# A change to a kernel

A Trainium2 kernel in raw Bass. Each change is traced through the code before it is run; then its result is given, and at the end why.

## The inputs

From the reference program:

~~~python
D_MODEL = 1024
BATCH = 1
SEQ = 512
DEPTH = 1
DEC_BATCH = 8
DEC_SEQ = 4
PAST_LEN = 256
PAGE_SIZE = 128
HEAD_DIM = 64
N_HEADS_FOX = 8
N_HEADS_DIL = 8
W_FOX = N_HEADS_FOX * HEAD_DIM
W_DIL = N_HEADS_DIL * HEAD_DIM
D_MIX = W_FOX + W_DIL
N_IN = 3 * W_FOX + 3 * W_DIL + N_HEADS_FOX
DIL_CONFIGS = ((128, 1), (512, 4), (2048, 16))
MAX_WINDOW = 2048
Q_BLOCK = 128
N_BUCKETS = 32
MAX_DISTANCE = 2048
N_KEYS = 128
N_EXPERTS = N_KEYS * N_KEYS
PEER_HEADS = 8
PEER_TOPK = 16
D_QUERY = 256
PEER_BLOCK = 256
RMS_EPS = 1e-6
FORGET_BIAS_INIT = 3.0
kernel_name = "hymba_fox_dilated_peer_step"
_drawn_inputs = setup_inputs
def setup_inputs(seed: int = 0) -> dict:
    key = jax.random.key(seed)
    ks = jax.random.split(key, 24)
    f32 = jnp.float32
    n_pages = PAST_LEN // PAGE_SIZE
    n_used = DEC_BATCH * n_pages
    n_pool = n_used + max(1, n_used // 4)
    win_buf = min(MAX_WINDOW, PAST_LEN)
    def nrm(k, shape, scale):
        return jax.random.normal(k, shape, f32) * scale
    return {
        "x_prompt": nrm(ks[0], (BATCH, SEQ, D_MODEL), 1.0),
        "x_sample": nrm(ks[1], (DEC_BATCH, DEC_SEQ, D_MODEL), 1.0),
        "cache_k_fox": nrm(ks[2], (DEPTH, n_pool, PAGE_SIZE, N_HEADS_FOX, HEAD_DIM), 1.0),
        "cache_v_fox": nrm(ks[3], (DEPTH, n_pool, PAGE_SIZE, N_HEADS_FOX, HEAD_DIM), 1.0),
        "cache_logf_fox": jax.nn.log_sigmoid(FORGET_BIAS_INIT + nrm(ks[4], (DEPTH, n_pool, PAGE_SIZE, N_HEADS_FOX), 1.0)),
        "cache_k_win": nrm(ks[5], (DEPTH, DEC_BATCH, win_buf, N_HEADS_DIL, HEAD_DIM), 1.0),
        "cache_v_win": nrm(ks[6], (DEPTH, DEC_BATCH, win_buf, N_HEADS_DIL, HEAD_DIM), 1.0),
        "page_table": jax.random.permutation(ks[7], n_pool)[:n_used].reshape(DEC_BATCH, n_pages).astype(jnp.int32),
        "g_attn": 1.0 + nrm(ks[8], (DEPTH, D_MODEL), 0.02),
        "w_in": nrm(ks[9], (DEPTH, D_MODEL, N_IN), D_MODEL ** -0.5),
        "b_fgate": FORGET_BIAS_INIT + nrm(ks[10], (DEPTH, N_HEADS_FOX), 0.1),
        "g_out_fox": 1.0 + nrm(ks[11], (DEPTH, W_FOX), 0.02),
        "g_out_dil": 1.0 + nrm(ks[12], (DEPTH, W_DIL), 0.02),
        "w_out": nrm(ks[13], (DEPTH, D_MIX, D_MODEL), D_MIX ** -0.5),
        "rel_bias": nrm(ks[14], (N_BUCKETS, N_HEADS_DIL), 0.5),
        "g_ffn": 1.0 + nrm(ks[15], (DEPTH, D_MODEL), 0.02),
        "w_query": nrm(ks[16], (DEPTH, D_MODEL, PEER_HEADS * D_QUERY), D_MODEL ** -0.5),
        "sub_keys": nrm(ks[17], (DEPTH, 2, N_KEYS, D_QUERY // 2), (D_QUERY // 2) ** -0.5),
        "u_experts": nrm(ks[18], (DEPTH, N_EXPERTS, D_MODEL), D_MODEL ** -0.5),
        "v_experts": nrm(ks[19], (DEPTH, N_EXPERTS, D_MODEL), (PEER_HEADS * PEER_TOPK) ** -0.5),
        "g_final": 1.0 + nrm(ks[20], (D_MODEL,), 0.02),
    }
def setup_inputs(seed=0):
    import zlib
    import numpy as np
    out = dict(_drawn_inputs(seed))
    spreads = {}
    factors = {'g_out_fox': 16.925, 'g_out_dil': 17.678, 'g_ffn': 30.288, 'g_final': 8.715}
    for name, (base, spread) in spreads.items():
        noise = np.random.default_rng([zlib.crc32(name.encode()), seed]).standard_normal(out[name].shape)
        drawn = base * np.exp(spread * noise) if base else spread * noise
        out[name] = jnp.asarray(drawn.astype(out[name].dtype))
    for name, factor in factors.items():
        out[name] = (out[name] * factor).astype(out[name].dtype)
    return out
~~~

## The kernel

This version passes the check below. Parts that the changes do not touch are left out, as marked.

~~~python
import math
import numpy as np
import concourse.bass as bass
from concourse import mybir
from contextlib import ExitStack
F32 = mybir.dt.float32
F32R = mybir.dt.float32r
U32 = mybir.dt.uint32
BF16 = mybir.dt.bfloat16
ACT = mybir.ActivationFunctionType
ALU = mybir.AluOpType
AX = mybir.AxisListType
P = 128
D = 1024
KD = D // P
SEQ, DEC_B, DEC_S, PAST = 512, 8, 4, 256
PAGE = 128
NS = DEC_B * DEC_S
NT = SEQ + NS
TT = SEQ // P + 1
NTP = TT * P
# ... lines 22 to 31 left out
TD = SEQ - P
# ... lines 33 to 39 left out
SR = NSLOT // SG
ROW = SG + 1
def rows(t):
    return P if t < TT - 1 else NS
def build(nc, A, O):
    ctx = ExitStack()
    persistent = ExitStack()
    def sem(name):
        return ctx.enter_context(nc.semaphore(name))
    def sb(stack, name, shape, dt=F32, side="left"):
        return stack.enter_context(nc.sbuf_tensor(name, shape, dt, side=side))
    def ps(stack, name, shape):
        return stack.enter_context(nc.psum_tensor(name, shape, F32))
# ... lines 53 to 58 left out
    with ctx:
# ... lines 60 to 65 left out
        mid_hi = sb(persistent, "mid_hi", [P, KD, NT], F32R)
        mid_lo = sb(persistent, "mid_lo", [P, KD, NT], F32R)
        mstat = sb(persistent, "mstat", [P, TT, 2])
        rows_done = sem("rows_done")
        tiles_done = sem("tiles_done")
        passed = sem("passed")
        brief_sems, late_sems = [], []
        def brief(name):
            brief_sems.append(nc.alloc_semaphore(name=name))
            return brief_sems[-1]
        def late_sem(name):
            late_sems.append(nc.alloc_semaphore(name=name))
            return late_sems[-1]
# ... lines 79 to 103 stand in the diff
            def clear(dve):
                nc.vector.memset(stat[:], 1.0).then_inc(cleared, 1)
            def mean(dve, g):
                a, b = GROUPS[g]
                dve.wait_ge(squared, b)
                nc.vector.tensor_scalar(stat[:, a:b], stat[:, a:b], 1.0 / D, EPS, ALU.mult, ALU.add).then_inc(meaned, 1)
            def invert(dve, g):
# ... lines 111 to 125 stand in the diff
                                        hi[:, k0:k0 + 4, t * P:t * P + r].bitcast(F32), ALU.subtract).then_inc(split_lo, 1)
            def first_group(dve):
                mean(dve, 0)
                invert(dve, 0)
            def scaled_rows(dve):
                row(dve, 0)
                row(dve, 1)
                mean(dve, 1)
                half_split_lo(dve, 0)
                half_split_lo(dve, 1)
                invert(dve, 1)
                for t in range(2, TT):
                    row(dve, t)
                    half_split_lo(dve, 2 * t - 2)
# ... lines 140 to 150 stand in the diff
                        for k in range(4):
                            d = (n % 2 * 4 + k) * P
# ... lines 153 to 159 stand in the diff
                count[0] += 1
                ins.then_inc(chain, 1)
                dve.wait_ge(chain, count[0])
            link(nc.vector.reciprocal(root, root))
            link(nc.vector.tensor_tensor(tmp, root, root, ALU.mult))
            link(nc.vector.tensor_tensor(tmp, tmp, x, ALU.mult))
            link(nc.vector.tensor_scalar(tmp, tmp, -0.5, 1.5, ALU.mult, ALU.add))
            return nc.vector.tensor_tensor(x, root, tmp, ALU.mult)
        def mm3(out, a_hi, a_lo, b_hi, b_lo, first, last):
            nc.tensor.matmul(out, a_hi, b_hi, start=first, stop=False)
            nc.tensor.matmul(out, a_hi, b_lo, start=False, stop=False)
            return nc.tensor.matmul(out, a_lo, b_hi, start=False, stop=last)
        def token_rows_product(st, tag, xhi, xlo, w, wld, w_dram, widths, evacuate, acc):
            w_tiles = len(widths)
            whi = sb(st, tag + "_whi", [P, 2, KD, max(widths)], F32R)
            wlo = sb(st, tag + "_wlo", [P, 2, KD, max(widths)], F32R)
            hi_done, lo_done, mm_done, out_done = (brief(f"{tag}_{n}") for n in ("hi_done", "lo_done", "mm_done", "out_done"))
            def on_sync(sp):
                for chunk in range(2, w_tiles):
                    sp.wait_ge(lo_done, chunk - 1)
                    sp.dma_start(w[:, chunk % 2, :, :widths[chunk]], w_dram[chunk]).then_inc(wld[chunk % 2], 16)
            def on_scalar(act, chunks=range(w_tiles)):
                for chunk in chunks:
                    act.wait_ge(wld[chunk % 2], 16 * (chunk // 2 + 1))
                    if chunk >= 2:
                        act.wait_ge(mm_done, (chunk - 1) * TT)
                    u, n = chunk % 2, widths[chunk]
                    nc.scalar.activation(whi[:, u, :, :n], w[:, u, :, :n], ACT.Copy).then_inc(hi_done, 1)
            def split_lo(dve, chunk):
                dve.wait_ge(hi_done, chunk + 1)
                u, n = chunk % 2, widths[chunk]
                nc.vector.tensor_tensor(wlo[:, u, :, :n], w[:, u, :, :n], whi[:, u, :, :n].bitcast(F32),
                                        ALU.subtract).then_inc(lo_done, 1)
            def first_on_vector(dve):
                dve.sem_inc(out_done, TT)
# ... lines 195 to 220 left out
        xhi = sb(proj, "xhi", [P, KD, NTP], F32R)
        xlo = sb(proj, "xlo", [P, KD, NTP], F32R)
# ... lines 223 to 226 left out
        with ExitStack() as st:
            x_in = sb(st, "x_in", [P, TT, D])
            gain = sb(st, "a_gain", [P, D])
            sq = sb(st, "a_sq", [P, D])
            xr = sb(st, "a_rows", [P, 2, D])
            stat, root, rtmp = (sb(st, "a_" + n, [P, TT]) for n in ("stat", "root", "rtmp"))
# ... lines 233 to 236 left out
            tp = [ps(st, f"a_tp{i}", [P, 4, P]) for i in range(3)]
            x_ld = [brief(f"x_ld{t}") for t in range(TT)]
            t_ld, t_clr, t_mm, t_ev, gain_ld, ident_ld = (brief("t_" + n) for n in ("ld", "clr", "mm", "ev", "gain", "ident"))
            n_sems = [brief("a_" + n) for n in NORM_SEMS]
            block = st.enter_context(nc.Block())
            @block.sync
            def _(sp):
# ... lines 244 to 247 left out
                sp.dma_start(gain[:], A["g_attn_row"].broadcast_to([P, D])).then_inc(gain_ld, 16)
# ... lines 249 to 257 left out
            @block.gpsimd
            def _(pool):
                nc.gpsimd.memset(xhi[:, :, NT:].bitcast(F32), 0.0)
                nc.gpsimd.memset(xlo[:, :, NT:].bitcast(F32), 0.0)
            def source(t):
# ... lines 263 to 269 stand in the diff
                    act.wait_ge(x_ld[t], 16)
                norm["statistics"](act, arrived)
                norm["split_hi"](act)
            @block.vector
            def _(dve):
                nc.vector.memset(relw[:], 0.0).then_inc(t_clr, 1)
                norm["clear"](dve)
                def gain_here():
                    dve.wait_ge(gain_ld, 16)
                def rows_of_bias():
                    dve.wait_ge(t_mm, 2)
                    nc.vector.tensor_scalar(brow[:, :SEQ], bp[:, :SEQ], SCALE8, None, ALU.mult).then_inc(t_ev, 1)
                    nc.vector.tensor_scalar(brow[:, SEQ:], bp[:, SEQ:], SCALE8, None, ALU.mult).then_inc(t_ev, 1)
                norm["first_group"](dve)
# ... lines 284 to 287 left out
            def _(pe):
                pe.wait_ge(ident_ld, 16)
                norm["turn"](pe, range(1))
                pe.wait_ge(t_ld, 48)
                nc.tensor.matmul(bp[:, :SEQ], relw[:], onehot[:, :SEQ], start=True, stop=True).then_inc(t_mm, 1)
                nc.tensor.matmul(bp[:, SEQ:], relw[:], onehot[:, SEQ:], start=True, stop=True).then_inc(t_mm, 1)
                norm["turn"](pe, range(1, TT))
# ... lines 295 to 304 left out
        with ExitStack() as st:
            w = w_qk
            whi = sb(st, "pwhi", [P, 2, KD, P], F32R)
            wlo = sb(st, "pwlo", [P, 2, KD, P], F32R)
# ... lines 309 to 313 left out
            hi_done, lo_done, mm_done, ev_done, kt_done, kn_done, k_out = (
# ... lines 315 to 327 left out
            def project_on_scalar(act):
                act.sem_inc(ev_done, 2)
                def split(m, u):
                    act.wait_ge(wld[u], 16 * m + 16)
                    act.wait_ge(mm_done, 2 * m + u + 1)
                    nc.scalar.activation(whi[:, u], w[:, u], ACT.Copy).then_inc(hi_done, 1)
                def turn(m, last):
# ... lines 335 to 364 left out
            def project_on_vector(dve):
# ... lines 366 to 368 left out
                def split(m, u):
                    dve.wait_ge(hi_done, 2 * m + u + 1)
                    nc.vector.tensor_tensor(wlo[:, u], w[:, u], whi[:, u].bitcast(F32), ALU.subtract).then_inc(lo_done, 1)
                def turn(m, last):
                    if last:
                        v_split_first(dve)
                    else:
                        split(m + 1, 0)
                    dve.wait_ge(ev_done, 2 * m + 4)
                    nc.vector.tensor_copy(qkT[:, 2 * m + 1, :], kz[:]).then_inc(kcopied, 1)
                    if not last:
                        split(m + 1, 1)
                        keep_k(dve, m)
# ... lines 382 to 739 left out
            def _(sp):
                project_on_sync(sp)
                values_on_sync(sp)
                attend_on_sync(sp)
            @block.gpsimd
            def _(pool):
                project_on_gpsimd(pool)
                attend_on_gpsimd(pool)
            @block.scalar
            def _(act):
                project_on_scalar(act)
                values_on_scalar(act)
                attend_on_scalar(act)
            @block.tensor
            def _(pe):
                project_on_tensor(pe)
                values_on_tensor(pe)
                attend_on_tensor(pe)
            @block.vector
            def _(dve):
                project_on_vector(dve)
                values_on_vector(dve)
                attend_on_vector(dve)
# ... lines 763 to 766 left out
        with ExitStack() as st:
# ... lines 768 to 791 left out
            def _(pool):
                nc.gpsimd.memset(qd[1][:], 0.0).then_inc(s["clear"], 1)
                pool.wait_ge(s["clear"], 3)
                spread_queries(1)
            @block.sync
            def _(sp):
                for u in range(2):
                    sp.dma_start(w_out[:, u], A["w_out"][u]).then_inc(w_out_loaded[u], 16)
                sp.dma_start(hmask[:], A["head_mask"]).then_inc(s["consts"], 16)
                sp.dma_start(sel[:], A["row_select"]).then_inc(s["consts"], 16)
                for b in range(DEC_B):
                    sp.wait_ge(s["s_mm"], b // GB + 1)
                    sp.dma_start(kc[:, b], A["k_win"][b]).then_inc(kwin[b // GB], 16)
                for b in range(DEC_B):
                    sp.wait_ge(s["pv"], b // GB + 1)
                    sp.dma_start(vc[:, b], A["v_win"][b].rearrange("(i p) n -> p i n", p=P)).then_inc(vwin[b // GB], 16)
# ... lines 808 to 815 left out
                nc.vector.tensor_copy(mstat[:, 0:TT - 1], stats.rearrange("p (t k) -> p t k", k=2)).then_inc(s["stat"], 1)
# ... lines 817 to 856 left out
                nc.vector.tensor_tensor(full_s[:], turned_o, gO[:].unsqueeze(2).broadcast_to([P, KD, NS]), ALU.mult).then_inc(s["turn"], 1)
# ... lines 858 to 860 left out
            def _(act):
                for i in range(4):
# ... lines 863 to 865 left out
                    nc.scalar.activation(E[:, i % 2], L[:, i % 2], ACT.Exp, bias=negm[:, i:i + 1], scale=-1.0,
                                         accum_out=den[:, i:i + 1]).then_inc(s["e"], 1)
# ... lines 868 to 871 left out
                for kind in range(2):
                    act.wait_ge(s["oev"], kind + 1)
                    nc.scalar.activation(sq_s[:], o_s[:, kind * 512:(kind + 1) * 512], ACT.Square,
                                         accum_out=mstat[:NS, TT - 1, kind:kind + 1]).then_inc(s["stat"], 1)
# ... lines 876 to 879 left out
            def _(pe):
# ... lines 881 to 937 left out
                last.then_inc(s["turn"], 1)
# ... lines 939 to 951 left out
        x2r = sb(tables, "x2r", [P, 2, D])
        query = ExitStack()
        x2hi, x2lo = mid_hi, mid_lo
        UR = 4
        uw = sb(query, "uw", [P, UR, KD, P])
        uhi = sb(query, "uhi", [P, 2, KD, P], F32R)
        ulo = sb(query, "ulo", [P, 2, KD, P], F32R)
        ge = sb(query, "gelu_out", [P, 2, TD])
        iota = sb(query, "iota", [P, P])
        pick = ExitStack()
# ... lines 962 to 964 left out
        slotT = sb(pick, "slotT", [P, 3, TD])
        early = ExitStack()
        w_q = sb(early, "qw", [P, 2, KD, P])
        keys = sb(early, "keys", [P, 2, NK])
        w_q_loaded = [sem(f"q_wld{u}") for u in range(2)]
        keys_loaded = sem("q_c")
        q_hi = sb(early, "qwhi", [P, 2, KD, P], F32R)
# ... lines 972 to 977 stand in the diff
            gain = sb(st, "f_gain", [P, D])
            whi = sb(st, "po_whi", [P, 2, KD, CW], F32R)
            wlo = sb(st, "po_wlo", [P, 2, KD, CW], F32R)
            partial = sb(st, "po_partial", [P, 2, CW])
            mroot, mtmp = (sb(st, "m_" + n, [P, TT, 2]) for n in ("root", "tmp"))
# ... lines 983 to 989 stand in the diff
            f_sems = [late_sem("f_" + n) for n in NORM_SEMS]
            block = st.enter_context(nc.Block())
            def source(t):
# ... lines 993 to 999 stand in the diff
                sp.dma_start(h[:NS, TT - 1, :], A["x_sample"]).then_inc(h_loaded, 16)
                sp.dma_start(gain[:], A["g_ffn_row"].broadcast_to([P, D])).then_inc(gain_ld, 16)
                for chunk in range(2, CHUNKS):
                    sp.wait_ge(lo_done, chunk - 1)
                    sp.dma_start(w_out[:, chunk % 2], A["w_out"][chunk]).then_inc(w_out_loaded[chunk % 2], 16)
                for u in range(2):
                    sp.dma_start(w_q[:, u], A["w_query"][u]).then_inc(w_q_loaded[u], 16)
                sp.dma_start(keys[:], A["sub_keys"]).then_inc(keys_loaded, 16)
                for r in range(UR):
                    sp.dma_start(uw[:, r], A["u_experts"][r]).then_inc(u_load[r], 16)
            @block.scalar
            def _(act):
                def split(chunk):
                    act.wait_ge(w_out_loaded[chunk % 2], 16 * (chunk // 2 + 1))
                    if chunk >= 2:
                        act.wait_ge(mm_done, (chunk - 1) * TT)
                    nc.scalar.activation(whi[:, chunk % 2], w_out[:, chunk % 2], ACT.Copy).then_inc(hi_done, 1)
                split(0)
                split(1)
                act.wait_ge(m_mean, 1)
                nc.scalar.activation(mroot[:], mstat[:], ACT.Sqrt).then_inc(m_root, 1)
                split(2)
                split(3)
# ... lines 1023 to 1047 stand in the diff
                split(0)
                split(1)
                dve.wait_ge(m_root, 1)
# ... lines 1051 to 1124 stand in the diff
        def hidden_gelu(act, m, i, store=True):
            act.wait_ge(h_mm, m + 3)
            act.wait_ge(ge_stored[i], (m - i) * 8 + 16)
            nc.scalar.activation(ge[:, i], hp[i][:, :TD], ACT.Gelu).then_inc(gelu_done, 1)
            if not store:
                return
            act.wait_ge(gelu_done, m + 3)
            act.dma_start(gelu_dram[:, bass.ds(m, 1)].rearrange("p i t -> p (i t)"), ge[:, i]).then_inc(ge_stored[i], 16)
        RT = 4
        QX, GX = 16, 8
        MIX = QX - 3
        NI = NCH // 2
        GTI = (NK - RT * NH - QX - GX) // NI
        G0 = RT * NH + QX
        assert G0 + GTI * NI + GX == NK and GTI % 2 == 0 and QX % 2 == 0 and GX % 2 == 0 and RT % 2 == 0
        table_prep = sem("table_prep")
        table_spread = sem("table_spread")
# ... lines 1142 to 1145 left out
        gathered = [sem(f"gathered{b}") for b in range(LOOK)]
# ... lines 1147 to 1151 left out
        TAIL = FIRST_DOTS + IN_TURNS
        assert PAIR_ROWS == LOOK and 0 < LAST_DOTS <= 3 * (GX - 3)
        names = ("tr", "trev", "cut", "oh", "dist", "first", "mm", "ev", "x2p", "tab", "dot", "act")
        gs = {n: sem("g_" + n) for n in names}
        u_table, v_table = A["u_rows"], A["v_experts"].rearrange("n p d -> (n p) d")
        def request(pool, n):
            row, b = divmod(n, ROW)
# ... lines 1159 to 1171 left out
        def last_fetch(pool, t):
            row, b = divmod(TAIL + t, ROW)
# ... lines 1174 to 1182 left out
        with ExitStack() as st:
            w = w_q
            whi, wlo = q_hi, q_lo
# ... lines 1186 to 1205 left out
            with ExitStack() as scores:
                zp = ps(scores, "qzp", [P, 2, SEQ])
                sp_ = ps(scores, "qsp", [P, 8, NK])
            gate = ExitStack()
            gp = [ps(gate, f"ggp{i}", [P, 4, P]) for i in range(2)]
            x2p = ps(gate, "x2p", [P, 2, D])
            tp = gp[0][:].rearrange("p a n -> p (a n)")[:, :TD]
            wld = w_q_loaded
            names = ("hi", "lo", "mm", "ev", "smm", "sev", "read", "topk", "exin", "ex", "sum", "chain", "clr")
            qs = {n: sem("q_" + n) for n in names}
            qs["c"] = keys_loaded
            def route_on_sync(sp):
                sp.dma_start(iota[:], A["iota"]).then_inc(qs["c"], 16)
                assert RT % UR == 0 and QX % UR == 0
# ... lines 1220 to 1232 stand in the diff
                    cols = slice(g * SR, (g + 1) * SR)
                    sp.dma_start(spread_idx[NS * g:NS * (g + 1), :, 0], sample_idx[:, cols]).then_inc(table_spread, 16)
                for e in range(MIX + UR, MIX + UR + 2):
                    u_fetch(sp, RT * NH + e, e % UR)
                sp.wait_ge(table_prep, 3)
                for g in range(SG):
                    cols = slice(g * SR, (g + 1) * SR)
                    sp.dma_start(spread_gate[NS * g:NS * (g + 1), :, 0], GG[:NS, TT - 1, cols]).then_inc(table_spread, 16)
                for e in range(MIX + UR + 2, QX + UR):
# ... lines 1242 to 1264 stand in the diff
                            request(pool, n)
# ... lines 1266 to 1272 stand in the diff
                def split(n, u, j):
                    act.wait_ge(wld[u], 16 * j + 16)
                    act.wait_ge(qs["mm"], n + 1)
                    nc.scalar.activation(whi[:, u], w[:, u], ACT.Copy).then_inc(qs["hi"], 1)
                def turn(j, last):
                    for u in range(2):
                        n = 2 * j + u
                        act.wait_ge(qs["mm"], n + 3)
# ... lines 1281 to 1288 stand in the diff
                        nc.scalar.activation(sc[:NS, u, TT - 1], sp_[:NS, TT - 1], ACT.Copy).then_inc(qs["sev"], 1)
# ... lines 1290 to 1311 stand in the diff
                    if e >= MIX:
                        act.wait_ge(gs["tr"], e - MIX + 1)
                        nc.scalar.activation(slotT[:, e - MIX], tp, ACT.Copy).then_inc(gs["trev"], 1)
# ... lines 1315 to 1321 stand in the diff
                        pe.wait_ge(qs["lo"], n + 3)
                        pe.wait_ge(qs["ev"], n + 1)
                        for k in range(KD):
                            for f in range(2):
                                last = mm3(zp[:, f, :HALF], whi[:, u, k], wlo[:, u, k],
# ... lines 1327 to 1333 stand in the diff
                        for t in range(TT):
                            r = rows(t)
                            last = nc.tensor.matmul(sp_[:r, t], qT[:, u, t * P:t * P + r], keys[:, u],
# ... lines 1337 to 1344 stand in the diff
                        pe.wait_ge(qs["ev"], 2 * NH + 1)
                        pe.wait_ge(table_prep, (2, 2, 3)[i])
                        if i:
                            pe.wait_ge(gs["trev"], i)
                        for t in range(TDT):
                            last = nc.tensor.transpose(tp[:, t * P:(t + 1) * P], (I1, I2, GG)[i][:, t + 1], ident[:])
                        last.then_inc(gs["tr"], 1)
            def route_on_vector(dve):
                nc.vector.memset(sc[:], 0.0).then_inc(qs["clr"], 1)
                dve.sem_inc(qs["read"], 1)
# ... lines 1355 to 1358 left out
                with dve.Fori(0, NH) as j:
# ... lines 1360 to 1375 left out
                    dve.sem_inc(qs["read"], 1)
# ... lines 1377 to 1426 left out
                nc.vector.tensor_copy(first[:].unsqueeze(2), heads[:, :, 0:1]).then_inc(qs["sum"], 1)
# ... lines 1428 to 1437 left out
                nc.vector.tensor_reduce(sm[:], heads, axis=AX.X, op=ALU.add).then_inc(qs["sum"], 1)
# ... lines 1439 to 1445 left out
        RING, AHEAD = 4, 2
# ... lines 1447 to 1461 left out
        MID, FREED, SEAM, UNUSED = 17024, 63552, 99904, 162112
# ... lines 1463 to 1486 left out
        def load_v(sp, m):
            to, landed, _ = v_place(m)
# ... lines 1489 to 1496 left out
        def load_gates(sp, m, n):
            where, landed, _, _ = gates_of(m)
# ... lines 1499 to 1543 left out
        GR = CH // 4
        groups = [(u, r) for u in range(2) for r in range(GR)]
# ... lines 1546 to 1564 left out
            def turn(pair, half, last):
                j = 2 * pair + half
                def group(i):
                    pe.wait_ge(gs["oh"], j * N2 + i + 1)
                    if i % 2:
                        pe.wait_ge(gs["first"], j * N2 // 2 + i // 2 + 1 + GR // 2)
                    pe.wait_ge(gs["ev"], j * N2 + i + 1)
                    for k in range(4):
                        last = nc.tensor.matmul(gp[i % 2][:, k], oh[:, i % RING, k], og[:, i % RING, k], start=True, stop=True)
                    last.then_inc(gs["mm"], 1)
                interleave(lambda i, part: hidden_product(pe, G0 + GTI * j + i, i % 2, (part,)), group)
# ... lines 1576 to 1585 left out
                nc.gpsimd.tensor_copy(chunkT[:, u], slotT[:, :, bass.ds((2 * j + u) * CH, CH)]).then_inc(gs["cut"], 1)
# ... lines 1587 to 1739 left out
            def turn(pair, half, last):
                j = 2 * pair + half
                for i in range(GTI):
                    u_fetch(sp, G0 + GTI * j + i + UR, slot(half, i))
                    if i:
                        store_hidden(sp, G0 + GTI * j + i - 1, (i - 1) % 2)
                store_hidden(sp, G0 + GTI * j + GTI - 1, (GTI - 1) % 2)
# ... lines 1747 to 1785 left out
                    nc.vector.tensor_tensor(h[:rows(t), t], h[:rows(t), t], source, ALU.add).then_inc(ns["sum"], 1)
                def gain(t, cols=slice(0, D)):
                    nc.vector.tensor_tensor(gained[:rows(t), t, cols], h[:rows(t), t, cols], gf[:rows(t), cols], ALU.mult).then_inc(ns["gain"], 1)
# ... lines 1789 to 1791 left out
                    nc.vector.tensor_scalar(ssq[:, a:b], ssq[:, a:b], 1.0 / D, EPS, ALU.mult, ALU.add).then_inc(ns["mean"], 1)
# ... lines 1793 to 1817 left out
                    nc.vector.tensor_tensor(h[:, LAST, cols], h[:, LAST, cols], va[2][:, f], ALU.add).then_inc(ns["sum"], 1)
# ... lines 1819 to 1824 left out
                nc.vector.tensor_scalar(ssq[:, a:a + 1], ssq[:, a:a + 1], 1.0 / D, EPS, ALU.mult, ALU.add).then_inc(ns["mean"], 1)
# ... lines 1826 to 1965 left out
            def _(sp):
                route_on_sync(sp)
                gate_on_sync(sp)
                value_on_sync(sp)
                final_on_sync(sp)
            @block.gpsimd
            def _(pool):
                route_on_gpsimd(pool)
                gate_on_gpsimd(pool)
                value_on_gpsimd(pool)
            @block.scalar
            def _(act):
                route_on_scalar(act)
                gate_on_scalar(act)
                value_on_scalar(act)
                final_on_scalar(act)
            @block.tensor
            def _(pe):
                route_on_tensor(pe)
                gate_on_tensor(pe)
                value_on_tensor(pe)
            @block.vector
            def _(dve):
                route_on_vector(dve)
                gate_on_vector(dve)
                value_on_vector(dve)
                final_on_vector(dve)
# ... lines 1993 to 2011 left out
    kind = np.zeros((2, 2 * NH), np.float32)
# ... lines 2013 to 2037 left out
    onehot, kind = bias_row_constants()
# ... lines 2039 to 2069 left out
    A = {k[3:]: nc.dram_tensor(k, a.shape, mybir.dt.from_np(a.dtype), kind="ExternalInput").ap() for k, a in arrays.items()}
# ... lines 2071 to 2080 left out
~~~

## The check

Each version is built for the chip and then run in the instruction-level simulator with its race detector on. The run must end, and the outputs must be finite and agree with the reference within bounds. A version can fail by a data race, a semaphore race, a deadlock, NaN or inf, wrong values, a read of memory that it has not written, or a refusal by the build. The simulator fills memory that was never written with NaN and refuses most reads of bytes that still belong to an earlier tile.

## Change 1, to the kernel above

~~~diff
--- before.py
+++ after.py
@@ -79,25 +79,26 @@
         def settle(eng):
             eng.sem_inc(passed, 1)
         NORM_SEMS = ("cleared", "squared", "meaned", "rooted", "inverted", "rowed", "turned", "split_hi", "split_lo", "chain")
-        def pipelined_norm(sems, source, row_of, slot_tiles, gain, stat, root, rtmp, sq, tp, hi, lo):
+        def pipelined_norm(sems, source, row_of, order, gain, stat, root, rtmp, sq, tp, hi, lo, GROUPS=((0, 3), (3, TT))):
             cleared, squared, meaned, rooted, inverted, rowed, turned, split_hi, split_lo, chain = sems
-            GROUPS = ((0, 3), (3, TT))
             HALVES = 2 * TT
-            def statistics(act, arrived):
-                for g, (a, b) in enumerate(GROUPS):
-                    for t in range(a, b):
+            def statistics(act, arrived, groups=range(len(GROUPS))):
+                for g in groups:
+                    a, b = GROUPS[g]
+                    for at in range(a, b):
+                        t = order[at]
                         r = rows(t)
-                        arrived(t)
-                        if t == 0:
+                        arrived(at)
+                        if at == 0:
                             act.wait_ge(cleared, 1)
                         else:
-                            act.wait_ge(squared, t)
-                        nc.scalar.activation(sq[:r], source(t), ACT.Square, accum_out=stat[:r, t:t + 1]).then_inc(squared, 1)
+                            act.wait_ge(squared, at)
+                        nc.scalar.activation(sq[:r], source(t), ACT.Square, accum_out=stat[:r, at:at + 1]).then_inc(squared, 1)
                     act.wait_ge(meaned, g + 1)
                     nc.scalar.activation(root[:, a:b], stat[:, a:b], ACT.Sqrt).then_inc(rooted, 1)
-            def half_split_hi(act):
-                for n in range(HALVES):
-                    t, k0 = n // 2, n % 2 * 4
+            def half_split_hi(act, halves=range(HALVES)):
+                for n in halves:
+                    t, k0 = order[n // 2], n % 2 * 4
                     r = rows(t)
                     act.wait_ge(turned, n + 1)
                     nc.scalar.activation(hi[:, k0:k0 + 4, t * P:t * P + r], tp[n % 3][:, :, :r], ACT.Copy).then_inc(split_hi, 1)
@@ -111,15 +112,16 @@
                 a, b = GROUPS[g]
                 dve.wait_ge(rooted, g + 1)
                 rsqrt_refined(dve, stat[:, a:b], root[:, a:b], rtmp[:, a:b], chain, 4 * g).then_inc(inverted, 1)
-            def row(dve, t):
-                g = 0 if t < GROUPS[0][1] else 1
+            def row(dve, at):
+                t = order[at]
+                g = sum(at >= b for _, b in GROUPS)
                 dve.wait_ge(inverted, g + 1)
-                if t >= 2:
-                    dve.wait_ge(turned, 2 * (t - 1))
+                if at >= 2:
+                    dve.wait_ge(turned, 2 * (at - 1))
                 r = rows(t)
-                nc.vector.scalar_tensor_tensor(row_of(t), source(t), stat[:r, t:t + 1], gain[:r], ALU.mult, ALU.mult).then_inc(rowed, 1)
+                nc.vector.scalar_tensor_tensor(row_of(t), source(t), stat[:r, at:at + 1], gain[:r], ALU.mult, ALU.mult).then_inc(rowed, 1)
             def half_split_lo(dve, n):
-                t, k0 = n // 2, n % 2 * 4
+                t, k0 = order[n // 2], n % 2 * 4
                 r = rows(t)
                 dve.wait_ge(split_hi, n + 1)
                 nc.vector.tensor_tensor(lo[:, k0:k0 + 4, t * P:t * P + r], tp[n % 3][:, :, :r],
@@ -140,11 +142,12 @@
                     half_split_lo(dve, 2 * t - 1)
                 half_split_lo(dve, HALVES - 2)
                 half_split_lo(dve, HALVES - 1)
-            def turn(pe, tiles):
-                for t in tiles:
+            def turn(pe, positions):
+                for at in positions:
+                    t = order[at]
                     r = rows(t)
-                    pe.wait_ge(rowed, t + 1)
-                    for n in (2 * t, 2 * t + 1):
+                    pe.wait_ge(rowed, at + 1)
+                    for n in (2 * at, 2 * at + 1):
                         if n >= 3:
                             pe.wait_ge(split_hi, n - 2)
                             pe.wait_ge(split_lo, n - 2)
@@ -153,7 +156,8 @@
                             last = nc.tensor.transpose(tp[n % 3][:, k, :r], row_of(t)[:, d:d + P], ident[:r, :r])
                         last.then_inc(turned, 1)
             return dict(statistics=statistics, split_hi=half_split_hi, clear=clear, first_group=first_group,
-                        scaled_rows=scaled_rows, turn=turn, mean=mean, invert=invert, row=row, split_lo=half_split_lo)
+                        scaled_rows=scaled_rows, turn=turn, mean=mean, invert=invert, row=row, split_lo=half_split_lo,
+                        hi=split_hi, lo=split_lo)
         def rsqrt_refined(dve, x, root, tmp, chain, start=0):
             count = [start]
             def link(ins):
@@ -263,7 +267,7 @@
                 return x_in[:rows(t), t]
             def row_of(t):
                 return xr[:rows(t), t % 2]
-            norm = pipelined_norm(n_sems, source, row_of, (0, 1), gain, stat, root, rtmp, sq, tp, xhi, xlo)
+            norm = pipelined_norm(n_sems, source, row_of, range(TT), gain, stat, root, rtmp, sq, tp, xhi, xlo)
             @block.scalar
             def _(act):
                 def arrived(t):
@@ -972,6 +976,29 @@
         q_lo = sb(early, "qwlo", [P, 2, KD, P], F32R)
         u_load = [sem(f"u_load{i}") for i in range(UR)]
         x2r_spread = sem("x2r_spread")
+        EARLY, hidden = 2, ExitStack()
+        hp = [ps(hidden, f"hp{i}", [P, SEQ]) for i in range(2)]
+        ge_stored = [sem(f"ge_stored{i}") for i in range(2)]
+        u_hi, u_lo, h_mm, gelu_done = (sem(n) for n in ("u_hi", "u_lo", "h_mm", "gelu_done"))
+        def u_fetch(sp, m, r):
+            sp.wait_ge(u_lo, m + 3 - UR)
+            sp.dma_start(uw[:, r], A["u_experts"][m]).then_inc(u_load[r], 16)
+        def u_split_hi(act, m, i, r):
+            act.wait_ge(u_load[r], (m - r) * (16 // UR) + 16)
+            act.wait_ge(h_mm, m + 1)
+            nc.scalar.activation(uhi[:, i], uw[:, r], ACT.Copy).then_inc(u_hi, 1)
+        def u_split_lo(pool, m, i, r):
+            pool.wait_ge(u_hi, m + 1)
+            nc.gpsimd.tensor_tensor(ulo[:, i], uw[:, r], uhi[:, i].bitcast(F32), ALU.subtract).then_inc(u_lo, 1)
+        def hidden_product(pe, m, i, parts=(0, 1)):
+            if 0 in parts:
+                pe.wait_ge(u_lo, m + 3)
+                pe.wait_ge(gelu_done, m + 1)
+            for k in range(parts[0] * KD // 2, (parts[-1] + 1) * KD // 2):
+                last = mm3(hp[i][:, :TD], uhi[:, i, k], ulo[:, i, k], x2hi[:, k, P:SEQ], x2lo[:, k, P:SEQ],
+                           k == 0, k == KD - 1)
+            if 1 in parts:
+                last.then_inc(h_mm, 1)
         with ExitStack() as st:
             CW = 256
             CHUNKS = D // CW
@@ -983,7 +1010,10 @@
             stat, root, rtmp = (sb(st, "f_" + n, [P, TT]) for n in ("stat", "root", "rtmp"))
             sq = sb(st, "f_sq", [P, D])
             xr = sb(st, "f_rows", [P, 2, D])
-            acc = [ps(st, f"po_acc{t}", [P, 2, CW]) for t in range(TT)]
+            acc = [hp[i][:].rearrange("p (a n) -> p a n", a=2) for i in range(2)] + [ps(st, f"po_acc{t}", [P, 2, CW]) for t in range(2, TT)]
+            OUT_ORDER = (1, 2, 3, 0, 4)
+            PRODUCTS = [(c, at) for c in range(2) for at in range(TT)] + [(2, 0), (2, 1), (3, 0), (3, 1)] + [(c, at) for at in range(2, TT) for c in (2, 3)]
+            COMPLETE = [PRODUCTS.index((3, at)) for at in range(TT)]
             tp = [ps(st, f"f_tp{i}", [P, 4, P]) for i in range(3)]
             hi_done, lo_done, mm_done, half_out, out_done, gain_ld, m_mean, m_root, m_chain, m_inv, q_split = (
                 late_sem("po_" + n) for n in ("hi", "lo", "mm", "half", "out", "gain", "m_mean", "m_root", "m_chain", "m_inv", "q_split"))
@@ -993,7 +1023,8 @@
                 return h[:rows(t), t]
             def row_of(t):
                 return x2r[:, 0] if t == 0 else x2r[:NS, 1] if t == TT - 1 else xr[:, t % 2]
-            norm = pipelined_norm(f_sems, source, row_of, (1, 2), gain, stat, root, rtmp, sq, tp, x2hi, x2lo)
+            norm = pipelined_norm(f_sems, source, row_of, OUT_ORDER, gain, stat, root, rtmp, sq, tp, x2hi, x2lo,
+                                  ((0, 2), (2, 3), (3, TT)))
             @block.sync
             def _(sp):
                 sp.dma_start(h[:, 0:TT - 1, :], A["x_prompt"].rearrange("(t p) d -> p t d", p=P)).then_inc(h_loaded, 16)
@@ -1023,25 +1054,41 @@
                 for u in range(2):
                     act.wait_ge(w_q_loaded[u], 16)
                     nc.scalar.activation(q_hi[:, u], w_q[:, u], ACT.Copy).then_inc(q_split, 1)
-                def arrived(t):
-                    act.wait_ge(out_done, (CHUNKS - 1) * TT + t + 1)
-                norm["statistics"](act, arrived)
-                norm["split_hi"](act)
+                act.sem_inc(gelu_done, 2)
+                for m in range(EARLY):
+                    u_split_hi(act, m, m, m)
+                def arrived(at):
+                    act.wait_ge(out_done, COMPLETE[at] + 1)
+                norm["statistics"](act, arrived, range(1))
+                norm["split_hi"](act, range(2))
+                norm["statistics"](act, arrived, range(1, 2))
+                norm["split_hi"](act, range(2, 6))
+                norm["statistics"](act, arrived, range(2, 3))
+                norm["split_hi"](act, range(6, 2 * TT))
+            @block.gpsimd
+            def _(pool):
+                for u in range(2):
+                    pool.wait_ge(q_split, u + 1)
+                    nc.gpsimd.tensor_tensor(q_lo[:, u], w_q[:, u], q_hi[:, u].bitcast(F32), ALU.subtract)
+                pool.sem_inc(u_lo, 2)
+                for m in range(EARLY):
+                    u_split_lo(pool, m, m, m)
             @block.vector
             def _(dve):
                 def split(chunk):
                     dve.wait_ge(hi_done, chunk + 1)
                     nc.vector.tensor_tensor(wlo[:, chunk % 2], w_out[:, chunk % 2], whi[:, chunk % 2].bitcast(F32),
                                             ALU.subtract).then_inc(lo_done, 1)
-                def add_to_h(chunk, t):
+                def add_to_h(n):
+                    chunk, at = PRODUCTS[n]
+                    t = OUT_ORDER[at]
                     r = rows(t)
                     cols = slice(chunk * CW, (chunk + 1) * CW)
-                    n = chunk * TT + t
                     dve.wait_ge(mm_done, n + 1)
-                    nc.vector.scalar_tensor_tensor(partial[:r, n % 2], acc[t][:r, 0], mstat[:r, t, 0:1], h[:r, t, cols],
+                    nc.vector.scalar_tensor_tensor(partial[:r, n % 2], acc[n % TT][:r, 0], mstat[:r, t, 0:1], h[:r, t, cols],
                                                    ALU.mult, ALU.add).then_inc(half_out, 1)
                     dve.wait_ge(half_out, n + 1)
-                    nc.vector.scalar_tensor_tensor(h[:r, t, cols], acc[t][:r, 1], mstat[:r, t, 1:2], partial[:r, n % 2],
+                    nc.vector.scalar_tensor_tensor(h[:r, t, cols], acc[n % TT][:r, 1], mstat[:r, t, 1:2], partial[:r, n % 2],
                                                    ALU.mult, ALU.add).then_inc(out_done, 1)
                 nc.vector.tensor_scalar(mstat[:], mstat[:], 1.0 / (NH * HD), EPS, ALU.mult, ALU.add).then_inc(m_mean, 1)
                 norm["clear"](dve)
@@ -1051,74 +1098,62 @@
                 rsqrt_refined(dve, mstat[:], mroot[:], mtmp[:], m_chain).then_inc(m_inv, 1)
                 dve.wait_ge(m_inv, 1)
                 dve.wait_ge(h_loaded, 32)
-                for chunk in range(CHUNKS - 1):
-                    for t in range(TT):
-                        if t == 2 and chunk >= 1:
-                            split(chunk + 1)
-                        add_to_h(chunk, t)
-                add_to_h(CHUNKS - 1, 0)
-                for u in range(2):
-                    dve.wait_ge(q_split, u + 1)
-                    nc.vector.tensor_tensor(q_lo[:, u], w_q[:, u], q_hi[:, u].bitcast(F32), ALU.subtract)
-                add_to_h(CHUNKS - 1, 1)
-                add_to_h(CHUNKS - 1, 2)
+                for n in range(COMPLETE[1] + 1):
+                    if n in (7, 10):
+                        split(2 if n == 7 else 3)
+                    add_to_h(n)
                 norm["mean"](dve, 0)
-                add_to_h(CHUNKS - 1, 3)
                 norm["invert"](dve, 0)
                 dve.wait_ge(gain_ld, 16)
                 norm["row"](dve, 0)
-                add_to_h(CHUNKS - 1, 4)
+                add_to_h(14)
                 norm["row"](dve, 1)
-                norm["mean"](dve, 1)
-                norm["row"](dve, 2)
+                add_to_h(15)
                 norm["split_lo"](dve, 0)
                 norm["split_lo"](dve, 1)
+                norm["mean"](dve, 1)
                 norm["invert"](dve, 1)
-                for t in range(3, TT):
-                    norm["row"](dve, t)
-                    norm["split_lo"](dve, 2 * t - 4)
-                    norm["split_lo"](dve, 2 * t - 3)
-                for n in range(2 * TT - 4, 2 * TT):
+                add_to_h(16)
+                norm["row"](dve, 2)
+                norm["split_lo"](dve, 2)
+                norm["split_lo"](dve, 3)
+                add_to_h(17)
+                add_to_h(18)
+                norm["split_lo"](dve, 4)
+                norm["split_lo"](dve, 5)
+                add_to_h(19)
+                norm["mean"](dve, 2)
+                norm["invert"](dve, 2)
+                norm["row"](dve, 3)
+                norm["row"](dve, 4)
+                for n in range(6, 2 * TT):
                     norm["split_lo"](dve, n)
             @block.tensor
             def _(pe):
-                for chunk in range(CHUNKS):
-                    pe.wait_ge(lo_done, chunk + 1)
-                    for t in range(TT):
-                        cols = slice(t * P, t * P + rows(t))
-                        if chunk:
-                            pe.wait_ge(out_done, (chunk - 1) * TT + t + 1)
-                        for kind in range(2):
-                            for k in range(4 * kind, 4 * kind + 4):
-                                last = mm3(acc[t][:rows(t), kind], mid_hi[:, k, cols], mid_lo[:, k, cols],
-                                           whi[:, chunk % 2, k], wlo[:, chunk % 2, k], k == 4 * kind, k == 4 * kind + 3)
-                        last.then_inc(mm_done, 1)
-                norm["turn"](pe, range(TT))
+                pe.sem_inc(h_mm, 2)
+                for n, (chunk, at) in enumerate(PRODUCTS):
+                    t = OUT_ORDER[at]
+                    cols = slice(t * P, t * P + rows(t))
+                    if at == 0:
+                        pe.wait_ge(lo_done, chunk + 1)
+                    if n >= TT:
+                        pe.wait_ge(out_done, n - TT + 1)
+                    for kind in range(2):
+                        for k in range(4 * kind, 4 * kind + 4):
+                            last = mm3(acc[n % TT][:rows(t), kind], mid_hi[:, k, cols], mid_lo[:, k, cols],
+                                       whi[:, chunk % 2, k], wlo[:, chunk % 2, k], k == 4 * kind, k == 4 * kind + 3)
+                    last.then_inc(mm_done, 1)
+                    if n in (15, 16, 18):
+                        norm["turn"](pe, ((15, 16, 18).index(n),))
+                pe.wait_ge(out_done, 16)
+                pe.wait_ge(norm["hi"], 6)
+                pe.wait_ge(norm["lo"], 6)
+                hidden_product(pe, 0, 0)
+                norm["turn"](pe, (3, 4))
+                pe.wait_ge(out_done, 17)
+                hidden_product(pe, 1, 1)
         nc.clear_and_free_semaphores(brief_sems + late_sems)
         nc.all_engine_barrier()
-        hidden = ExitStack()
-        hp = [ps(hidden, f"hp{i}", [P, SEQ]) for i in range(2)]
-        ge_stored = [sem(f"ge_stored{i}") for i in range(2)]
-        u_hi, u_lo, h_mm, gelu_done = (sem(n) for n in ("u_hi", "u_lo", "h_mm", "gelu_done"))
-        def u_fetch(sp, m, r):
-            sp.wait_ge(u_lo, m + 3 - UR)
-            sp.dma_start(uw[:, r], A["u_experts"][m]).then_inc(u_load[r], 16)
-        def u_split_hi(act, m, i, r):
-            act.wait_ge(u_load[r], (m - r) * (16 // UR) + 16)
-            act.wait_ge(h_mm, m + 1)
-            nc.scalar.activation(uhi[:, i], uw[:, r], ACT.Copy).then_inc(u_hi, 1)
-        def u_split_lo(pool, m, i, r):
-            pool.wait_ge(u_hi, m + 1)
-            nc.gpsimd.tensor_tensor(ulo[:, i], uw[:, r], uhi[:, i].bitcast(F32), ALU.subtract).then_inc(u_lo, 1)
-        def hidden_product(pe, m, i, parts=(0, 1)):
-            if 0 in parts:
-                pe.wait_ge(u_lo, m + 3)
-                pe.wait_ge(gelu_done, m + 1)
-            for k in range(parts[0] * KD // 2, (parts[-1] + 1) * KD // 2):
-                last = mm3(hp[i][:, :TD], uhi[:, i, k], ulo[:, i, k], x2hi[:, k, P:SEQ], x2lo[:, k, P:SEQ],
-                           k == 0, k == KD - 1)
-            if 1 in parts:
-                last.then_inc(h_mm, 1)
         def store_hidden(sp, m, i):
             sp.wait_ge(gelu_done, m + 3)
             sp.dma_start(gelu_dram[:, bass.ds(m, 1)].rearrange("p i t -> p (i t)"), ge[:, i]).then_inc(ge_stored[i], 16)
@@ -1220,13 +1255,15 @@
                 for g in range(1, SG):
                     sp.dma_start(x2r[NS * g:NS * (g + 1), 1], x2r[:NS, 1]).then_inc(x2r_spread, 16)
                 sp.dma_start(slot_sum[:], A["slot_sum"]).then_inc(x2r_spread, 16)
+                for r in range(EARLY):
+                    u_fetch(sp, UR + r, r)
                 with sp.Fori(0, NH - 1) as j:
                     for u in range(2):
                         sp.wait_ge(qs["lo"], 2 * j + u + 3)
                         sp.dma_start(w[:, u], A["w_query"][2 * j + 2 + u]).then_inc(wld[u], 16)
                     for r in range(RT):
-                        u_fetch(sp, RT * j + UR + r, r % UR)
-                for e in range(MIX + UR):
+                        u_fetch(sp, RT * j + UR + EARLY + r, (EARLY + r) % UR)
+                for e in range(EARLY, MIX + UR):
                     u_fetch(sp, RT * NH + e, e % UR)
                 sp.wait_ge(table_prep, 2)
                 for g in range(SG):
@@ -1242,23 +1279,22 @@
                     u_fetch(sp, RT * NH + e, e % UR)
             def route_on_gpsimd(pool):
                 pool.sem_inc(qs["lo"], 4)
-                pool.sem_inc(u_lo, 2)
                 def split(n, u):
                     pool.wait_ge(qs["hi"], n + 1)
                     nc.gpsimd.tensor_tensor(wlo[:, u], w[:, u], whi[:, u].bitcast(F32), ALU.subtract).then_inc(qs["lo"], 1)
                 def turn(j, last):
                     for u in range(2):
-                        u_split_lo(pool, RT * j + 2 + u, u, (2 + u) % UR)
+                        u_split_lo(pool, RT * j + EARLY + 2 + u, u, (EARLY + 2 + u) % UR)
                         if not last:
                             split(2 * j + 2 + u, u)
                     for i in range(2, RT):
-                        u_split_lo(pool, RT * j + 2 + i, i % 2, (2 + i) % UR)
-                u_split_lo(pool, 0, 0, 0)
-                u_split_lo(pool, 1, 1, 1)
+                        u_split_lo(pool, RT * j + EARLY + 2 + i, i % 2, (EARLY + 2 + i) % UR)
+                for u in range(2):
+                    u_split_lo(pool, EARLY + u, u, (EARLY + u) % UR)
                 with pool.Fori(0, NH - 1) as j:
                     turn(j, False)
                 turn(NH - 1, True)
-                for e in range(QX - 1):
+                for e in range(EARLY, QX - 1):
                     u_split_lo(pool, RT * NH + e + 2, e % 2, (e + 2) % UR)
                     if e == QX - 3:
                         for n in range(SG):
@@ -1266,7 +1302,6 @@
             def route_on_scalar(act):
                 act.sem_inc(qs["ev"], 1)
                 act.sem_inc(qs["sev"], 1)
-                act.sem_inc(gelu_done, 2)
                 act.sem_inc(ge_stored[0], 16)
                 act.sem_inc(ge_stored[1], 16)
                 act.wait_ge(qs["clr"], 1)
@@ -1281,8 +1316,8 @@
                         act.wait_ge(qs["smm"], n + 1)
                         nc.scalar.activation(qT[:, u].rearrange("p (a b) -> p a b", a=2), zp[:, :, :HALF],
                                              ACT.Copy).then_inc(qs["ev"], 1)
-                        u_split_hi(act, RT * j + 2 + u, u, (2 + u) % UR)
-                        hidden_gelu(act, RT * j + u, u)
+                        u_split_hi(act, RT * j + EARLY + 2 + u, u, (EARLY + 2 + u) % UR)
+                        hidden_gelu(act, RT * j + EARLY + u, u)
                         act.wait_ge(qs["smm"], n + 3)
                         act.wait_ge(qs["read"], j + 1)
                         nc.scalar.activation(sc[:, u, 0:TT - 1], sp_[:, 0:TT - 1], ACT.Copy)
@@ -1290,22 +1325,23 @@
                         if not last:
                             split(n + 2, u, j + 1)
                     for i in range(2, RT):
-                        u_split_hi(act, RT * j + 2 + i, i % 2, (2 + i) % UR)
-                        hidden_gelu(act, RT * j + i, i % 2)
+                        u_split_hi(act, RT * j + EARLY + 2 + i, i % 2, (EARLY + 2 + i) % UR)
+                        hidden_gelu(act, RT * j + EARLY + i, i % 2)
                 act.sem_inc(qs["hi"], 2)
-                u_split_hi(act, 0, 0, 0)
-                u_split_hi(act, 1, 1, 1)
+                for u in range(2):
+                    u_split_hi(act, EARLY + u, u, (EARLY + u) % UR)
+                    hidden_gelu(act, u, u)
                 with act.Fori(0, NH - 1) as j:
                     turn(j, False)
                 turn(NH - 1, True)
-                for e in range(QX):
+                for e in range(EARLY, QX):
                     if e < QX - 1:
                         u_split_hi(act, RT * NH + e + 2, e % 2, (e + 2) % UR)
                     hidden_gelu(act, RT * NH + e, e % 2)
-                    if e < 2:
+                    if e < EARLY + 2:
                         act.wait_ge(qs["sev"], 2 * NH + 1)
                         act.wait_ge(x2r_spread, 16 * SG)
-                        nc.scalar.activation(x2p[:, e], x2r[:, e], ACT.Copy).then_inc(gs["x2p"], 1)
+                        nc.scalar.activation(x2p[:, e - EARLY], x2r[:, e - EARLY], ACT.Copy).then_inc(gs["x2p"], 1)
                     if e == MIX:
                         act.wait_ge(qs["exin"], 1)
                         nc.scalar.activation(GG[:], GG[:], ACT.Exp).then_inc(qs["ex"], 1)
@@ -1315,7 +1351,6 @@
             def route_on_tensor(pe):
                 pe.sem_inc(qs["mm"], 2)
                 pe.sem_inc(qs["smm"], 2)
-                pe.sem_inc(h_mm, 2)
                 with pe.Fori(0, NH) as j:
                     for u in range(2):
                         n = 2 * j + u
@@ -1327,7 +1362,7 @@
                                            x2hi[:, k, f * HALF:(f + 1) * HALF], x2lo[:, k, f * HALF:(f + 1) * HALF],
                                            k == 0, k == KD - 1)
                         last.then_inc(qs["mm"], 1)
-                        hidden_product(pe, RT * j + u, u)
+                        hidden_product(pe, RT * j + EARLY + u, u)
                         pe.wait_ge(qs["ev"], n + 2)
                         pe.wait_ge(qs["sev"], n + 1)
                         pe.wait_ge(qs["c"], 32)
@@ -1337,8 +1372,8 @@
                                                     start=True, stop=True)
                         last.then_inc(qs["smm"], 1)
                     for i in range(2, RT):
-                        hidden_product(pe, RT * j + i, i % 2)
-                for e in range(QX):
+                        hidden_product(pe, RT * j + EARLY + i, i % 2)
+                for e in range(EARLY, QX):
                     hidden_product(pe, RT * NH + e, e % 2)
                     if e >= MIX:
                         i = e - MIX
~~~

### Trace

1. The hunks in order.
- `pipelined_norm`: `slot_tiles` becomes `order`, `GROUPS` becomes a parameter, `stat` columns and semaphore counts go by position `at`, and the dict gains `hi` and `lo`.
- First norm: order `range(TT)`.
- `hp`, `ge_stored`, `u_hi`, `u_lo`, `h_mm`, `gelu_done` and the expert helpers are defined before the output block. `acc[0:2]` become views of `hp`.
- `OUT_ORDER`, `PRODUCTS` and `COMPLETE` are new; ACT, DVE and PE are reordered. A gpsimd block takes over `q_lo` and makes `ulo` for m=0,1.
- Routing: sync, gpsimd, scalar and tensor shift by `EARLY`=2; the `x2p` copies move to e=2,3.

2. First norm. With `GROUPS=((0,3),(3,5))`, `sum(at >= b)` gives 0 for at 0..2 and 1 for 3,4, as the old test did. `order[at]` is `at`. `HALVES` is set before the default `range(HALVES)` is evaluated. Behaviour is unchanged.

3. PSUM. `hp` takes 2 banks, the other `acc` 3, `tp` 3: eight of eight, as before (5+3). An `hp` view is 2x256 fp32 = 2 KiB. Kind 0 ends its group before kind 1's start clears that bank's bits, so no open sum is lost.

4. Products by hand: n=0..4 chunk 0, 5..9 chunk 1, 10=(2,0), 11=(2,1), 12=(3,0), 13=(3,1), 14=(2,2), 15=(3,2), 16=(2,3), 17=(3,3), 18=(2,4), 19=(3,4). `COMPLETE`=[12,13,15,17,19]. Bank n%5 is reused only after `pe.wait_ge(out_done, n - TT + 1)`, meaning add n-5 has completed. DVE adds in the same order 0..19, so the counts name the right products.

5. Are weights ready and not overwritten early? `lo_done` is waited at n=0,5,10,12, which covers 14..19 too. ACT `split(2)` waits `mm_done` 5 and `split(3)` waits 10: slots 0 and 1 are free by then. DVE `split(3)` now precedes add 10. It needs `mm_done` 10, and product 9 needs only `out_done` 5. No cycle arises, and no chunk 4 disturbs slot 0.

6. `x2hi, x2lo = mid_hi, mid_lo`: does a split overwrite columns still to be multiplied? `turn(0)` follows product 15 (tile 1 finished at 12), `turn(1)` follows 16 (tile 2 at 13), `turn(2)` follows 18 (tile 3 at 15), and the rest follow 19. The Trainium skill's TensorE page states that matmuls complete in program order, so `turned` implies those reads are over, and `split_hi` waits for `turned`.

7. The interlock around the tail, by values.
- ACT group 0 needs `out_done` 13 and 14. DVE has done adds 0..13, then `mean(0)` (squared 2), `invert(0)`, `row(0)`.
- Add 14 needs `mm_done` 15, whose product needs `out_done` 10. Add 15 needs `out_done` 11. PE then turns position 0 on `rowed` 1.
- `split_lo` 0,1 follow ACT's halves 0,1. ACT position 2 needs `out_done` 16, already reached. `mean(1)` and `invert(1)` proceed.
- PE product 16 and `turn(1)`: half 3 needs hi and lo counts of 1, both given. Add 16, `row(2)` (turned 2), `split_lo` 2,3.
- Products 17,18 need 13 and 14; `turn(2)` needs `rowed` 3, lo 2 and then lo 3, all given. Adds 17,18, `split_lo` 4,5, add 19.
- Group 2 needs 18 and 20. `row(4)` needs `turned` 6, complete before the final PE stretch. Halves 6..9 drain normally.
No wait looks forward.

8. Buffers under the new order. Tiles 1,2,3 use `xr` slots 1,0,1. `row(2)` reuses slot 1 after `turned` 2, when position 0 has been read. Tiles 0 and 4 use separate `x2r` slots. `rsqrt_refined` starts at 0, 4, 8, with four links each. Is DVE's reading of its own `h` ordered? `inverted` passes through ACT's `squared`, which follows `out_done` 14, 16 or 20 for the respective groups; that is a completion chain.

9. Early experts. `h_mm` is raised by 2 first on PE, `gelu_done` by 2 on ACT, `u_lo` by 2 on Pool. `u_split_hi(0/1)` waits `u_load` 16 and `h_mm` 1/2. Product 0 waits `u_lo` 3, product 1 waits 4. `hidden_product` reads columns P:SEQ, tiles 1..3, exactly positions 0..2: hi 6 and lo 6 cover all six halves. `hp[0]` was last read by add 15 (`out_done` 16), `hp[1]` by add 16 (`out_done` 17). Both are waited for.

10. `q_lo` on Pool: each slot waits `q_split` u+1, and all operands are SBUF. The two subtracts carry no increment of their own, but their first reader lies beyond the block's end and `nc.all_engine_barrier()`. The kept semaphores are in neither `brief_sems` nor `late_sems`, so their values survive: `u_hi` 2, `u_lo` 4, `h_mm` 4, `gelu_done` 2. Six more names coexist with the late ones; the total depends on omitted lines.

11. Routing fetches. Slots 0,1 get m=4,5 on `u_lo` 3,4, already true. Loop m=4j+6+r goes to slot (2+r)%4: j=0 gives 6..9, j=6 gives 30..33. The tail begins at 34 and reaches 51. For m=4 the load wait is 4*4+16=32, the second load of slot 0; for m=6 in slot 2 it is also 32.

12. Splits and products. Before the loop: splits 2,3, gelus 0,1. Split 2 needs `h_mm` 3. Gelu 0 raises `gelu_done` to 3, which product 2 needs together with `u_lo` 5. Turn j: splits 4j+4..4j+7, products and gelus 4j+2..4j+5. At m=2, `ge_stored[0]` must be 32: 16 preset plus store 0. Last turn: splits 32..35, products 30..33; the tail's splits 36..48, products and gelus 34..47. The old end values are kept.
Is there a cycle between `w` and `uw` on sync? At j=1 `w` needs `lo` 5, from Pool's split(2) after `u_split_lo(4)`; m=4 was fetched before the loop. Fetch 8 needs `u_lo` 7, that same split. It closes.

13. `x2p[:, e - EARLY]` still takes indices 0,1 after `sev` 17 and `x2r_spread`. Its later readers are partly left out, but `gs["x2p"]` still gets two increments.

14. Weighing: nothing fails in the printed lines. The riskiest new access is `hidden_product(pe, 0, 0)` into a former accumulator bank from freshly overwritten `mid` columns; `pe.wait_ge(out_done, 16)` and the `norm["hi"]` and `norm["lo"]` waits at 6 close it. The remaining doubt is the semaphore total and the omitted lines. The version is expected to pass.

Verdict before the run: it passes the check (chance of passing: 88 in 100).

### Result

The version passed the check. It also gave the right result on a Trainium2 chip.

## Why change 1 passed

A near version deadlocked:

~~~text
DeadlockException: Deadlock detected!
simulate(): machine quiescent with 22 timeline(s) still parked — deadlock:
  core 0 I-3350: parked on SemWait { wait: SyncWait { sync_type: semaphore, id: 228, ant_name: Some("f_meaned"), wait_mode: sem_ge_imm, wait_value: Some(2), wait_reg: None }, receive_overhead_ns: 8 }
  core 0 I-3496: parked on SemWait { wait: SyncWait { sync_type: semaphore, id: 233, ant_name: Some("f_split_hi"), wait_mode: sem_ge_imm, wait_value: Some(1), wait_reg: None }, receive_overhead_ns: 7 }
[cut]
~~~

From that version to this one:

~~~diff
--- before.py
+++ after.py
@@ -1060,6 +1060,8 @@
                 def arrived(at):
                     act.wait_ge(out_done, COMPLETE[at] + 1)
-                norm["statistics"](act, arrived, range(2))
-                norm["split_hi"](act, range(6))
+                norm["statistics"](act, arrived, range(1))
+                norm["split_hi"](act, range(2))
+                norm["statistics"](act, arrived, range(1, 2))
+                norm["split_hi"](act, range(2, 6))
                 norm["statistics"](act, arrived, range(2, 3))
                 norm["split_hi"](act, range(6, 2 * TT))
~~~

The delicate place is the hand-over between ACT and DVE in the output block. DVE issues `norm["split_lo"](dve, 0)` and `norm["split_lo"](dve, 1)` before `norm["mean"](dve, 1)`. The first waits for `split_hi` 1 and the second for 2; only then is `meaned` raised to 2. ACT must therefore issue halves 0 and 1 before its own wait for `meaned` 2. The line that keeps this right is `norm["split_hi"](act, range(2))`, placed between `norm["statistics"](act, arrived, range(1))` and `norm["statistics"](act, arrived, range(1, 2))`.

The near version had `norm["statistics"](act, arrived, range(2))` first. Group 1 then waits for `meaned` 2 while no half has been copied, and DVE waits for `split_hi` 1. The message shows both ends: I-3350 parked on `f_meaned` with value 2, and I-3496 parked on `f_split_hi` with value 1. It names no engines; the code ties the first to ACT and likely the second to DVE. PE's wait for `split_hi` 1 at half 3 comes only after `rowed` 2 and could match too.

The deciding rule comes from the code: each engine takes its waits in program order, so two engines must not each place the other's needed increment behind their own wait.

The trace in hindsight. The forecast was right. Step 7 decided it: it sets "`split_lo` 0,1 follow ACT's halves 0,1" before `mean(1)`, which is the order that the near version broke, though it never writes out ACT's wait for `meaned` 2. Recounted and found right: `COMPLETE` [12,13,15,17,19], the waits at `out_done` 16 and 17, `u_lo` 3 and 4 for the early products, the fetches 30..33 and the tail products 34..47. Step 14 calls the product into the old accumulator bank the riskiest access; the near version's run shows a risk in the ACT order instead. The semaphore total of step 10 and the later `x2p` readers of step 13 rested on left-out lines; the pass settles both for this build and this check.

To carry over. When a pipelined norm is cut into more groups and one engine interleaves the halves of one group with the mean of the next, list the waits and increments of both engines in program order and check that the halves awaited before `mean(g)` are issued before the other engine's wait for `meaned` g+1.
